# A change to a kernel

A Trainium2 kernel in raw Bass. Each change is traced through the code before it is run; then its result is given, and at the end why.

## The inputs

From the reference program:

~~~python
D_MODEL = 1024
BATCH = 1
SEQ = 1024
DEPTH = 1
FOX_HEADS = 8
FOX_HEAD_DIM = 64
FOX_WIDTH = FOX_HEADS * FOX_HEAD_DIM
Q_BLOCK = 128
RWKV_HEADS = 8
RWKV_HEAD_DIM = 64
RWKV_WIDTH = RWKV_HEADS * RWKV_HEAD_DIM
DECAY_LORA = 64
AAA_LORA = 64
GATE_LORA = 128
LN_X_EPS = 64e-5
N_BRANCHES = 2
SHIFT_WIDTH = 3 * RWKV_WIDTH + DECAY_LORA + AAA_LORA + GATE_LORA
IN_SPLITS = [FOX_WIDTH, 2 * FOX_WIDTH, 3 * FOX_WIDTH, 3 * FOX_WIDTH + FOX_HEADS,
             3 * FOX_WIDTH + FOX_HEADS + SHIFT_WIDTH]
D_IN = 3 * FOX_WIDTH + FOX_HEADS + SHIFT_WIDTH + N_BRANCHES * D_MODEL
RWKV_SPLITS = [RWKV_WIDTH, 2 * RWKV_WIDTH, 3 * RWKV_WIDTH, 3 * RWKV_WIDTH + DECAY_LORA,
               3 * RWKV_WIDTH + DECAY_LORA + AAA_LORA]
N_GROUPS = 4
EXPERTS_PER_GROUP = 8
N_EXPERTS = N_GROUPS * EXPERTS_PER_GROUP
TOP_K = 2
D_EXPERT = 512
MOE_BLOCK = 128
NORM_EPS = 1e-6
kernel_name = 'fox_rwkv7_hmoe_adaln_block'
~~~

The reference program's inputs, by name, type and shape:

~~~text
x: float32 [1, 1024, 1024]
c: float32 [1, 1024]
ada_w: float32 [1, 1024, 6144]
ada_b: float32 [1, 6144]
norm1_g: float32 [1, 1024]
w_in: float32 [1, 1024, 5384]
fox_forget_b: float32 [1, 8]
shift_mu: float32 [1, 1792]
rwkv_w0: float32 [1, 512]
rwkv_w2: float32 [1, 64, 512]
rwkv_a0: float32 [1, 512]
rwkv_a2: float32 [1, 64, 512]
rwkv_g2: float32 [1, 128, 512]
rwkv_k_k: float32 [1, 512]
rwkv_k_a: float32 [1, 512]
rwkv_r_k: float32 [1, 8, 64]
ln_x_g: float32 [1, 512]
ln_x_b: float32 [1, 512]
w_out_fox: float32 [1, 512, 1024]
w_out_rwkv: float32 [1, 512, 1024]
w_o: float32 [1, 1024, 1024]
norm2_g: float32 [1, 1024]
router_group_w: float32 [1, 1024, 4]
router_group_b: float32 [1, 4]
router_expert_w: float32 [1, 1024, 32]
router_expert_b: float32 [1, 32]
exp_w1: float32 [1, 32, 1024, 512]
exp_w3: float32 [1, 32, 1024, 512]
exp_w2: float32 [1, 32, 512, 1024]
final_g: float32 [1024]
~~~

## The kernel

This version passes the check below. Parts that the changes do not touch are left out, as marked.

~~~python
from contextlib import ExitStack
import numpy as np
import concourse.bass as bass
from concourse import mybir
F32 = mybir.dt.float32
F32R = mybir.dt.float32r
I32 = mybir.dt.int32
ALU = mybir.AluOpType
ACT = mybir.ActivationFunctionType
AX = mybir.AxisListType
P = 128
D = 1024
S = 1024
TT = S // P
KT = D // P
H = 8
HD = 64
W = H * HD
NC5 = 512
LORA = 64
GLORA = 128
SHIFT = 3 * W + 2 * LORA + GLORA
COL_V = 2 * W
COL_F = 3 * W
COL_R = COL_F + H
COL_G = COL_R + SHIFT
CHUNK = 64
# ... lines 28 to 31 left out
EPS = 1e-6
LN_EPS = 64e-5
EXPM05 = float(np.exp(-0.5))
OVERFLOW_BLOCKS = 2 * S // P
BLOCKS = E + OVERFLOW_BLOCKS
# ... lines 37 to 43 stand in the diff
    def __init__(self, nc, ctx):
        self.nc = nc
        self.pool = [ctx.enter_context(nc.semaphore(f"stage_{i}")) for i in range(self.POOL)]
        self.lasting = {n: ctx.enter_context(nc.semaphore(n)) for n in LASTING + SOFTWARE_DMA}
# ... lines 48 to 52 left out
    def next_stage(self, stage):
        used = [self.pool[i].num for i in range(len(self.names))]
        self.names = {}
        assert used == list(range(used[0], used[0] + len(used)))
        with self.nc.Block(f"{stage}_cleared") as block:
            @block.gpsimd
            def _(pool):
                pool.sem_clear(range(used[0], used[0] + len(used)))
class Ring:
    def __init__(self, sig, ring, ins):
        self.sig, self.ring = sig, ring
        ada = ins["ada_w"][0].rearrange("(p k) n -> p k n", k=KT)
        w_in = ins["w_in"][0].rearrange("(k p) n -> p k n", p=P)
# ... lines 66 to 70 left out
        self.order = mod[:4]
        for i, c in enumerate(self.proj):
            self.order += [c] + mod[4 + i:5 + i] if i < 8 else [c]
        self.turn = {(kind, j): i for i, (kind, j, _) in enumerate(self.order)}
    def load(self, sp, turns):
        for i in turns:
            src = self.order[i][2]
            if i >= 2:
                sp.wait_ge(self.sig("ring_used"), i - 1)
            sp.dma_start(self.ring[:, i % 2, :, 0:src.shape[2]], src).then_inc(self.sig(f"chunk_in{i % 2}"), 16)
    def arrived(self, eng, i):
        eng.wait_ge(self.sig(f"chunk_in{i % 2}"), 16 * (i // 2 + 1))
    def accumulate(self, nc, dve, link, j, c_silu, dst):
# ... lines 84 to 91 left out
        last.then_inc(self.sig("ring_used"), 1)
        dve.wait_ge(self.sig("ring_used"), i + 1)
class Link:
    def __init__(self, eng, sem, start=0):
        self.eng, self.sem, self.n = eng, sem, start
    def __call__(self, ins):
# ... lines 98 to 209 stand in the diff
        nc.tensor.matmul(out, a_hi, b_hi, start=(i == 0), stop=False)
# ... lines 211 to 237 stand in the diff
            return slice(32 * (j % 4), 32 * (j % 4) + 1), (j - 4) // 4
        SUM_BEFORE = 9
        def bc_bank(i):
# ... lines 241 to 247 stand in the diff
            sp.wait_ge(sig("ncum_out"), 16)
            sp.wait_ge(sig("ncum_lo_out"), 16)
            for e in range(2):
# ... lines 251 to 256 stand in the diff
            pool.wait_ge(sig("ncum_lo"), 1)
            for j in range(4, 12):
                row, place = bias_place(j)
                pool.dma_start(f_work[row, place, :], ins["ada_b"][:, j * NC5:(j + 1) * NC5]).then_inc(sig("bias_in"), 16)
            for b in range(3):
                pool.wait_ge(sig(f"qk_out{b}"), 16 * ((16 + 2 - b) // 3))
            pool.dma_start(mu_bc, ins["shift_mu"].partition_broadcast(P).rearrange("p a n -> p (a n)")).then_inc(sig("mu_in"), 16)
            for m in range(RWKV_TILES + 1):
                if m < RWKV_TILES:
                    i, cols, n = rwkv_part(m)
# ... lines 267 to 271 left out
                if m >= 1:
                    i, cols, n = rwkv_part(m - 1)
                    pool.wait_ge(sig("shift_sum"), m)
                    pool.dma_start(dram["p_mix"][i * P:(i + 1) * P, cols], shifted[:, (m - 1) % 2, 0:n]).then_inc(sig(f"mix_out{(m - 1) % 2}"), 16)
# ... lines 276 to 278 left out
        def _(dve):
            link = Link(dve, sig("dve_link_p"))
            tt, stt, ts = nc.vector.tensor_tensor, nc.vector.scalar_tensor_tensor, nc.vector.tensor_scalar
# ... lines 282 to 289 stand in the diff
                if m == 0:
                    dve.wait_ge(sig("mu_in"), 16)
                dve.wait_ge(sig(f"prev_in{m % 2}"), 16 * (m // 2 + 1))
                tt(new, new, cur, ALU.subtract).then_inc(sig("shift_diff"), 1)
                dve.wait_ge(sig("shift_diff"), m + 1)
# ... lines 295 to 303 stand in the diff
            for half in range(2):
                dve.wait_ge(sig("f_abs"), half + 1)
                ts(f_min, bank[half][0:H, :], f_b[:], 0.0, ALU.add, ALU.min).then_inc(sig("f_min"), 1)
                dve.wait_ge(sig("f_ln"), half + 1)
                dve.wait_ge(sig("f_min"), half + 1)
                tt(f_min, f_abs, f_min, ALU.subtract).then_inc(sig("f_neg"), 1)
                dve.wait_ge(sig("f_neg"), half + 1)
                nc.vector.tensor_tensor_scan(ncum[:, half, :], const["ones"][0:H, 0:1].to_broadcast([H, NC5]), f_min, ncum[:, 0, NC5 - 1:NC5] if half else 0.0,
                                             ALU.mult, ALU.add).then_inc(sig("ncum"), 1)
# ... lines 313 to 315 left out
            for j in range(len(proj)):
                kind, num, _ = proj[j]
                for i in range(8):
                    fill = 8 * j + i
# ... lines 320 to 330 left out
                if j == 7:
                    dve.wait_ge(sig("bias_in"), 16 * 8)
                    for m in range(4, 12):
                        row, place = bias_place(m)
# ... lines 335 to 343 left out
        def _(act):
            def high(j):
                kind, num, src = proj[j]
                i, n = weights.turn[kind, num], src.shape[2]
# ... lines 348 to 356 stand in the diff
                act.wait_ge(sig("f_full"), half + 1)
                if half:
                    act.wait_ge(sig("f_neg"), 1)
                nc.scalar.activation(f_abs, bank[half][0:H, :], ACT.Abs, bias=f_b[:]).then_inc(sig("f_abs"), 1)
                act.wait_ge(sig("f_abs"), half + 1)
                nc.scalar.activation(f_abs, f_abs, ACT.Exp, scale=-1.0).then_inc(sig("f_exp"), 1)
# ... lines 363 to 370 left out
            staged, out3 = 0, [0, 0, 0]
            for j, (kind, num, src) in enumerate(proj):
                n = src.shape[2]
                if j == SUM_BEFORE:
                    for i in range(8):
                        act.wait_ge(sig("bc_full"), i + 1)
                        nc.scalar.activation(mod_dst(4 + i), bc_bank(i), ACT.Copy).then_inc(sig("bc_evac"), 1)
                for i in range(8):
                    fill = 8 * j + i
                    ps = bank[2 + fill % 4]
                    act.wait_ge(sig("proj_full"), fill + 1)
# ... lines 382 to 395 stand in the diff
                        nc.scalar.activation(stage[:, b, 0:n], ps[:, 0:n], ACT.Sigmoid if kind == "gate" else ACT.Copy).then_inc(sig("proj_evac"), 1)
                        act.wait_ge(sig("proj_evac"), fill + 1)
                        rows = slice(i * P, (i + 1) * P)
                        dst = {"v": lambda: dram["v"][rows, :],
                               "rwkv": lambda: dram["p_rwkv"][1 + i * P:1 + (i + 1) * P, num * NC5:num * NC5 + n],
                               "gate": lambda: dram["gates"][rows, num * NC5:num * NC5 + n]}[kind]()
                        act.dma_start(dst, stage[:, b, 0:n]).then_inc(sig(f"staged_out{b}"), 16)
                        staged += 1
                    if i == 1 and j >= 1 and j + 1 < len(proj):
                        high(j + 1)
            for b in range(3):
                act.wait_ge(sig(f"staged_out{b}"), 16 * ((staged + 2 - b) // 3))
                act.wait_ge(sig(f"qk_out{b}"), 16 * ((16 + 2 - b) // 3))
# ... lines 409 to 419 stand in the diff
                    pe.wait_ge(sig("mod_biased"), 8)
                    for i in range(8):
                        if i >= 4:
# ... lines 423 to 441 stand in the diff
    rows = slice((2 * j + e) * HD, (2 * j + e + 1) * HD)
    into = lambda dst, src: sp.dma_start(dst.bitcast(F32), src).then_inc(sig(f"qk_in{e}{j % 2}"), 16)
    for part in range(2):
        half = slice(part * HD, (part + 1) * HD)
        into(places[half, 0, e, :], dram["qk"][0, part, rows, :])
        into(places[half, 1, e, :], dram["qk"][1, 0, rows, :])
# ... lines 448 to 450 left out
def attend(nc, sig, bank, const, keep, ins, dram, ready, qk_even):
    psum = const["psum"]
    PAIRS = H // 2
    HALF = TT // 2
# ... lines 455 to 457 left out
    with ExitStack() as ctx:
        sb = lambda name, shape, dt=F32: ctx.enter_context(nc.sbuf_tensor(name, shape, dt))
# ... lines 460 to 469 left out
        block = ctx.enter_context(nc.Block("attend"))
# ... lines 471 to 476 left out
        def tiles(n, part):
# ... lines 478 to 513 left out
        def _(pool):
            nc.gpsimd.memset(causal[:], 0.0).then_inc(sig("att_const"), 1)
            pool.wait_ge(sig("att_const"), 1)
            nc.gpsimd.affine_select(out=causal[:], in_=causal[:], compare_op=ALU.is_ge, fill=NEG, base=0,
                                    pattern=[[-1, P]], channel_multiplier=1).then_inc(sig("att_const"), 1)
            pool.wait_ge(sig("att_const"), 2)
            prepare_recur(nc, pool, sig, const, ready)
        @block.tensor
        def _(pe):
# ... lines 523 to 541 left out
            def flip(e, part):
# ... lines 543 to 553 left out
                        last = nc.tensor.transpose(bank[4 + part][:, i * P:(i + 1) * P], probs[:, e, n % 2, k * P:(k + 1) * P], const["ident"][:])
# ... lines 555 to 582 left out
        def _(act):
            def exponent(e):
                def piece(n):
# ... lines 586 to 590 left out
                    nc.scalar.activation(probs[:, e, n % 2, 0:width(n)], scores(e)[:, 0:width(n)], ACT.Exp,
                                         bias=neg_max[:, e, n:n + 1], accum_out=row_sum[:, e, n:n + 1]).then_inc(sig(f"probs{e}"), 1)
# ... lines 593 to 642 left out
    ends = np.cumsum([0, 2 * 2 * W, 2 * (2 * LORA + GLORA), W])
    rk, lo, lora_w = (flat[:, int(a):int(b)] for a, b in zip(ends, ends[1:]))
    sb = lambda name, shape, dt=F32: ctx.enter_context(nc.sbuf_tensor(name, shape, dt))
# ... lines 646 to 671 left out
    link = Link(pool, sig("pool_link_a"))
    tri, ident_c, up_mask, low_mask, grow, wide = (ready[n] for n in ("tri", "ident_c", "up_mask", "low_mask", "grow", "wide"))
    tt = nc.gpsimd.tensor_tensor
    def select(ap, pattern, cm, base, op):
        link(nc.gpsimd.affine_select(out=ap, in_=ap, compare_op=op, fill=0.0, base=base,
                                     pattern=pattern, channel_multiplier=cm))
# ... lines 678 to 689 left out
    HALF = CHUNK // 2
# ... lines 691 to 704 left out
    ident = const["ident"]
    PAIRS = H // 2
    with ExitStack() as ctx:
        sb = lambda name, shape: ctx.enter_context(nc.sbuf_tensor(name, shape, F32))
# ... lines 709 to 737 left out
        block = ctx.enter_context(nc.Block("recur"))
# ... lines 739 to 761 left out
        def arrived(eng, t):
            eng.wait_ge(sig(f"cur_in{t % 2}"), 32 * ((t + 1) // 2))
# ... lines 764 to 773 left out
            def load(t):
                rows_t = slice(t * P, (t + 1) * P)
                if t >= 2:
                    sp.wait_ge(sig("tm"), 4 * (t - 1))
                    sp.wait_ge(sig("bonus"), t - 1)
                if t >= 4:
                    sp.wait_ge(sig("y_full"), 2 * (t - 3))
                sp.dma_start(rk[:, t % 2, :], dram["p_mix"][rows_t, 0:2 * W]).then_inc(sig(f"cur_in{t % 2}"), 16)
                sp.dma_start(v[:, t % 4, :], dram["p_mix"][rows_t, 2 * W:3 * W]).then_inc(sig(f"cur_in{t % 2}"), 16)
# ... lines 783 to 802 left out
                nc.gpsimd.tensor_tensor(norm_k[:], norm_k[:], const["neghalf"][:], ALU.pow).then_inc(sig("kk_rn"), 1)
            def y_norm(t):
                pool.wait_ge(sig("y_var"), t + 1)
                nc.gpsimd.tensor_tensor(norm_y[:], norm_y[:], const["neghalf"][:], ALU.pow).then_inc(sig("y_rstd"), 1)
# ... lines 807 to 1308 left out
    ident, psum = const["ident"], const["psum"]
    WK = W // P
    with ExitStack() as ctx:
        sb = lambda name, shape, dt=F32: ctx.enter_context(nc.sbuf_tensor(name, shape, dt))
# ... lines 1313 to 1317 left out
        block = ctx.enter_context(nc.Block("blend"))
        @block.sync
        def _(sp):
            def load(t):
                b = t % 2
                rows = slice(t * P, (t + 1) * P)
                if t >= 2:
                    sp.wait_ge(sig("o_fox_lo"), t - 1)
                    sp.wait_ge(sig("o_flipped"), t - 1)
                sp.dma_start(o_in[:, b, 1, :], dram["o_rwkv"][rows, :]).then_inc(sig(f"o_rwkv_in{b}"), 16)
                sp.dma_start(o_in[:, b, 0, :].rearrange("p (k t) -> p k t", t=P),
                             dram["o_fox_t"][:, rows].rearrange("(k p) t -> p k t", p=P)).then_inc(sig(f"o_fox_in{b}"), 16)
# ... lines 1330 to 1349 left out
            def flip(t):
                pe.wait_ge(sig(f"o_rwkv_in{t % 2}"), 16 * (t // 2 + 1))
                if t >= 2:
                    pe.wait_ge(sig("o_rwkv_lo"), t - 1)
                for k in range(WK):
                    last = nc.tensor.transpose(bank[t % 2][:, k * P:(k + 1) * P], o_in[:, t % 2, 1, k * P:(k + 1) * P], ident[:])
                last.then_inc(sig("o_flipped"), 1)
# ... lines 1357 to 1390 left out
            def high(t):
                b = t % 2
                if t >= 2:
                    act.wait_ge(sig("branches_full"), 2 * (t - 1))
                act.wait_ge(sig(f"o_fox_in{b}"), 16 * (t // 2 + 1))
                copy(o_r[:, b, 0, 0, :], o_in[:, b, 0, :], "o_fox_hi")
                act.wait_ge(sig("o_flipped"), t + 1)
                copy(o_r[:, b, 1, 0, :], bank[b], "o_rwkv_hi")
# ... lines 1399 to 1415 left out
            def low(t):
                b = t % 2
                dve.wait_ge(sig("o_fox_hi"), t + 1)
                tt(o_r[:, b, 0, 1, :], o_in[:, b, 0, :], o_r[:, b, 0, 0, :].bitcast(F32), ALU.subtract).then_inc(sig("o_fox_lo"), 1)
                dve.wait_ge(sig("o_rwkv_hi"), t + 1)
                tt(o_r[:, b, 1, 1, :], bank[b], o_r[:, b, 1, 0, :].bitcast(F32), ALU.subtract).then_inc(sig("o_rwkv_lo"), 1)
# ... lines 1422 to 1447 left out
    ident, psum = const["ident"], const["psum"]
    mod_bc, logits = keep["mod_bc"], keep["logits"]
    GE = G + E
    with ExitStack() as ctx:
        sb = lambda name, shape, dt=F32: ctx.enter_context(nc.sbuf_tensor(name, shape, dt))
# ... lines 1453 to 1456 left out
        x_in = sb("ow_x", [P, 2, D])
# ... lines 1458 to 1463 left out
        block = ctx.enter_context(nc.Block("outward"))
        @block.sync
        def _(sp):
            for t in range(TT):
                if t >= 2:
                    sp.wait_ge(sig("x_mid"), t - 1)
                sp.dma_start(x_in[:, t % 2, :], ins["x"][0, t * P:(t + 1) * P, :]).then_inc(sig(f"ow_x_in{t % 2}"), 16)
                if t == 0:
                    sp.dma_start(w_route[:, :, 0:G], ins["router_group_w"][0].rearrange("(p k) n -> p k n", k=KT)).then_inc(sig("w_route_in"), 16)
                    sp.dma_start(w_route[:, :, G:GE], ins["router_expert_w"][0].rearrange("(p k) n -> p k n", k=KT)).then_inc(sig("w_route_in"), 16)
                    sp.dma_start(b_route[:, 0:G], ins["router_group_b"].partition_broadcast(P).rearrange("p a n -> p (a n)")).then_inc(sig("b_route_in"), 16)
                    sp.dma_start(b_route[:, G:GE], ins["router_expert_b"].partition_broadcast(P).rearrange("p a n -> p (a n)")).then_inc(sig("b_route_in"), 16)
# ... lines 1476 to 1479 left out
                nc.gpsimd.tensor_tensor(ms[:, t:t + 1], ms[:, t:t + 1], const["neghalf"][:, 0:1], ALU.pow).then_inc(sig("ow_rstd"), 1)
# ... lines 1481 to 1512 left out
            def flip(t):
                pe.wait_ge(sig("h_mid"), t + 1)
                if t >= 1:
                    pe.wait_ge(sig("h_t"), t)
                for k in range(KT):
                    last = nc.tensor.transpose(psum[:, 4 * NC5 + k * P:4 * NC5 + (k + 1) * P], h_mid[:, t % 2, k * P:(k + 1) * P], ident[:])
                last.then_inc(sig("h_flipped"), 1)
# ... lines 1520 to 1543 left out
            def high(t):
                if t >= 2:
                    act.wait_ge(sig("w_o_full"), t - 1)
                copy(m_r[:, t % 2, 0], mixed_t[:, :, t * P:(t + 1) * P], "m_hi")
# ... lines 1548 to 1567 left out
            def low(t):
                dve.wait_ge(sig("m_hi"), t + 1)
                tt(m_r[:, t % 2, 1], mixed_t[:, :, t * P:(t + 1) * P], m_r[:, t % 2, 0].bitcast(F32), ALU.subtract).then_inc(sig("m_lo"), 1)
# ... lines 1571 to 1602 left out
    psum = const["psum"]
    BIG = 1024.0
    with ExitStack() as ctx:
        sb = lambda name, shape, dt=F32: ctx.enter_context(nc.sbuf_tensor(name, shape, dt))
        ones = sb("rt_ones", [P, P])
        before = sb("rt_before", [P, P])
# ... lines 1609 to 1617 left out
        place = sb("rt_place", [P, 2, 2, TT])
# ... lines 1619 to 1627 left out
        both = sb("rt_both", [P, TT, E])
# ... lines 1629 to 1644 left out
        block = ctx.enter_context(nc.Block("route"))
# ... lines 1646 to 1650 left out
        def _(sp):
            prefetch_weights(nc, sp, sig, keep, ins)
# ... lines 1653 to 1666 left out
        def _(act):
            act.wait_ge(sig("rt_gshift"), 1)
            nc.scalar.activation(gexp[:], gexp[:], ACT.Exp).then_inc(sig("rt_gexp"), 1)
            act.wait_ge(sig("rt_ratio"), 1)
            nc.scalar.activation(best[:, 1, :], best[:, 1, :], ACT.Exp).then_inc(sig("rt_ratio_exp"), 1)
# ... lines 1672 to 1685 left out
            nc.tensor.transpose(bank[3][:, 0:BLOCKS], by_block[:], const["ident"][0:BLOCKS, 0:BLOCKS]).then_inc(sig("pairs_flipped"), 1)
# ... lines 1687 to 1788 left out
def experts(nc, sig, bank, const, keep, ins, dram, out):
    psum, ident = const["psum"], const["ident"]
# ... lines 1791 to 1793 left out
    with ExitStack() as ctx:
        sb = lambda name, shape, dt=F32: ctx.enter_context(nc.sbuf_tensor(name, shape, dt))
        x_in = sb("ex_x", [P, 2, D])
# ... lines 1797 to 1810 left out
        mod_bc, pair_w = keep["mod_bc"], keep["pair_w"]
        block = ctx.enter_context(nc.Block("experts"))
# ... lines 1813 to 1859 left out
                nc.gpsimd.tensor_tensor(spare[:], const["neghalf"][:, 0:1], const["neghalf"][:, 0:1], ALU.mult)
# ... lines 1861 to 1892 left out
                nc.gpsimd.tensor_tensor(ms[:, t:t + 1], ms[:, t:t + 1], const["neghalf"][:, 0:1], ALU.pow).then_inc(sig("cb_rstd"), 1)
# ... lines 1894 to 2016 left out
        def _(dve):
            def low(out, whole, high):
                return nc.vector.tensor_tensor(out, whole, high.bitcast(F32), ALU.subtract)
            def x_lo(par, pair):
                dve.wait_ge(sig(f"x_hi{par}"), pair + 1)
                parts = [x_t[:, par, i].rearrange("p k t -> p (k t)") for i in range(2)]
# ... lines 2023 to 2032 left out
            def slot(blk, before, behind):
# ... lines 2034 to 2051 left out
                parts = [hid_t[:, par, i].rearrange("p k t -> p (k t)") for i in range(2)]
# ... lines 2053 to 2056 left out
            tt, stt, ts = nc.vector.tensor_tensor, nc.vector.scalar_tensor_tensor, nc.vector.tensor_scalar
# ... lines 2058 to 2075 left out
        def _(pool):
            nc.gpsimd.memset(const["ident"][:], 0.0).then_inc(sig("const_set"), 1)
            nc.gpsimd.memset(const["ones"][:], 1.0).then_inc(sig("const_set"), 1)
            nc.gpsimd.memset(const["neghalf"][:], -0.5).then_inc(sig("const_set"), 1)
            pool.wait_ge(sig("const_set"), 1)
            nc.gpsimd.affine_select(out=const["ident"][:], in_=const["ident"][:], compare_op=ALU.not_equal, fill=1.0,
                                    base=0, pattern=[[-1, P]], channel_multiplier=1).then_inc(sig("const_set"), 1)
            pool.wait_ge(sig("const_set"), 4)
def build(nc, ins, out):
    dram = {
        "p_rwkv": nc.dram_tensor("p_rwkv", (S + 1, SHIFT), F32, kind="Internal").ap(),
        "p_mix": nc.dram_tensor("p_mix", (S, SHIFT), F32, kind="Internal").ap(),
        "qk": nc.dram_tensor("qk", (2, 2, W, S), F32, kind="Internal").ap(),
# ... lines 2089 to 2092 left out
        "gates": nc.dram_tensor("gates", (S, 2 * D), F32, kind="Internal").ap(),
        "x_mid": nc.dram_tensor("x_mid", (S, D), F32, kind="Internal").ap(),
        "h_mid": nc.dram_tensor("h_mid", (S, D), F32, kind="Internal").ap(),
        "pair_rows": nc.dram_tensor("pair_rows", (2 * S, D), F32, kind="Internal").ap(),
    }
    with ExitStack() as ctx:
        sig = Signals(nc, ctx)
        psum = ctx.enter_context(nc.psum_tensor("psum", [P, 8 * NC5], F32))
        bank = [psum[:, i * NC5:(i + 1) * NC5] for i in range(8)]
        sb = lambda name, shape, dt=F32: ctx.enter_context(nc.sbuf_tensor(name, shape, dt))
        const = {"ident": sb("ident", [P, P]), "ones": sb("ones", [P, P]), "neghalf": sb("neghalf", [P, H]), "psum": psum}
        keep = {"mod_bc": sb("mod_bc", [P, 5, D])}
        keep["c_silu"] = sb("c_silu", [P, KT])
        shared = {}
        for name, shape, dt in (("w_ring", [P, 2, KT, NC5], F32), ("qk_even", [P, 4, 2, S], F32R), ("tm_fm", [P, 2 * KT * NC5], F32),
                                ("mixed_t", [P, KT, S], F32), ("w2", [P, 2, FE // P, D], F32)):
            with nc.sbuf_tensor(name, shape, dt) as tensor:
# ... lines 2110 to 2112 left out
        keep["logits"] = keep["mod_bc"][:, 4, 0:TT * (G + E)].rearrange("p (t e) -> p t e", e=G + E)
        constants(nc, sig, const)
        sig.next_stage("constants")
        with ExitStack() as early:
            sbe = lambda name, shape, dt=F32: early.enter_context(nc.sbuf_tensor(name, shape, dt))
            keep["h_hi"] = sbe("h_hi", [P, KT, S], F32R)
# ... lines 2119 to 2128 stand in the diff
                ready = recur_buffers(nc, inner, raw)
                attend(nc, sig, bank, const, keep, ins, dram, ready, keep["qk_even"])
                sig.next_stage("attend")
                recur(nc, sig, bank, const, keep, ins, ready, raw, dram, shared["tm_fm"])
                sig.next_stage("recur")
# ... lines 2134 to 2165 left out
~~~

## The check

Each version is built for the chip and then run in the instruction-level simulator with its race detector on. The run must end, and the outputs must be finite and agree with the reference within bounds. A version can fail by a data race, a semaphore race, a deadlock, NaN or inf, wrong values, a read of memory that it has not written, or a refusal by the build. The simulator fills memory that was never written with NaN and refuses most reads of bytes that still belong to an earlier tile.

## Change 1, to the kernel above

~~~diff
--- before.py
+++ after.py
@@ -37,7 +37,7 @@
 ROWS = BLOCKS * P
 LASTING = ("chunk_in0", "chunk_in1", "ring_used", "raw_in0", "raw_in1", "raw_in2", "raw_in3",
            "w13_in00", "w13_in01", "w13_in10", "w13_in11", "w2_in0", "w2_in1", "qk_in00", "qk_in01", "qk_in10", "qk_in11")
-SOFTWARE_DMA = ("g1_in", "adab_in", "fb_in", "wf_in", "g2_in", "zrow_out", "mu_in", "prev_in0", "prev_in1", "mix_out0", "mix_out1", "x_mid_out0", "x_mid_out1",
+SOFTWARE_DMA = ("fb_in", "g2_in", "zrow_out", "mu_in", "prev_in0", "prev_in1", "mix_out0", "mix_out1", "x_mid_out0", "x_mid_out1",
                 "h_mid_out0", "h_mid_out1", "bias_in", "x_in_e0", "x_in_e1", "y_out0", "y_out1")
 class Signals:
     POOL = 100
@@ -98,112 +98,6 @@
         self.n += 1
         ins.then_inc(self.sem, 1)
         self.eng.wait_ge(self.sem, self.n)
-def modulate(nc, sig, bank, const, keep, ins, dram, weights):
-    h_hi, h_lo, c_silu = keep["h_hi"], keep["h_lo"], keep["c_silu"]
-    HALF = TT // 2
-    with ExitStack() as ctx:
-        sb = lambda name, shape, dt=F32: ctx.enter_context(nc.sbuf_tensor(name, shape, dt))
-        x_in = sb("x_in", [P, TT, D])
-        acc = sb("mod_acc", [P, 2, D])
-        full = sb("h_full", [P, 3, NC5])
-        sq = sb("x_sq", [P, D])
-        c_col = sb("c_col", [P, KT])
-        g1_col = sb("g1_col", [P, KT])
-        b_col = sb("b_col", [P, 2 * KT])
-        cols = sb("mod_cols", [P, 2 * KT])
-        ss = sb("ss", [P, TT])
-        zero = sb("zero_row", [1, SHIFT])
-        block = ctx.enter_context(nc.Block("modulate"))
-        @block.sync
-        def _(sp):
-            sp.dma_start(c_col[:], ins["c"][0].rearrange("(p k) -> p k", k=KT)).then_inc(sig("c_in"), 16)
-            for t in range(TT):
-                sp.dma_start(x_in[:, t, :], ins["x"][0, t * P:(t + 1) * P, :]).then_inc(sig(f"x_in{t}"), 16)
-                if t < 2:
-                    weights.load(sp, [t])
-            weights.load(sp, range(2, 6))
-        @block.gpsimd
-        def _(pool):
-            pool.dma_start(g1_col[:], ins["norm1_g"][0].rearrange("(k p) -> p k", p=P), allow_slow_non_contiguous=True).then_inc(sig("g1_in"), 16)
-            pool.dma_start(b_col[:], ins["ada_b"][0, 0:2 * D].rearrange("(k p) -> p k", p=P), allow_slow_non_contiguous=True).then_inc(sig("adab_in"), 16)
-            pool.dma_start(keep["w_f"][:], ins["w_in"][0].rearrange("(k p) n -> p k n", p=P)[:, :, COL_F:COL_R]).then_inc(sig("wf_in"), 16)
-            nc.gpsimd.memset(zero[:], 0.0).then_inc(sig("zrow"), 1)
-            pool.wait_ge(sig("zrow"), 1)
-            pool.dma_start(dram["p_rwkv"][0:1, :], zero[:]).then_inc(sig("zrow_out"), 16)
-            for t in range(TT):
-                pool.wait_ge(sig("x_ms"), t + 1)
-                nc.gpsimd.tensor_tensor(ss[:, t:t + 1], ss[:, t:t + 1], const["neghalf"][:, 0:1], ALU.pow).then_inc(sig("x_rstd"), 1)
-            pool.wait_ge(sig("zrow_out"), 16)
-            pool.wait_ge(sig("wf_in"), 16)
-        @block.vector
-        def _(dve):
-            link = Link(dve, sig("dve_link_a"))
-            tt, stt, ts = nc.vector.tensor_tensor, nc.vector.scalar_tensor_tensor, nc.vector.tensor_scalar
-            dve.wait_ge(sig("c_sig"), 1)
-            link(tt(c_silu[:], c_silu[:], c_col[:], ALU.mult))
-            for t in range(TT):
-                dve.wait_ge(sig("x_ss"), t + 1)
-                ts(ss[:, t:t + 1], ss[:, t:t + 1], 1.0 / D, EPS, ALU.mult, ALU.add).then_inc(sig("x_ms"), 1)
-                dve.wait_ge(sig("x_rstd"), t + 1)
-                ts(x_in[:, t, :], x_in[:, t, :], ss[:, t:t + 1], None, ALU.mult).then_inc(sig("xn_ready"), 1)
-                if t % 2 == 1:
-                    j = t // 2
-                    weights.accumulate(nc, dve, link, j, c_silu, acc[:, j // 2, (j % 2) * NC5:(j % 2 + 1) * NC5])
-                    nc.vector.engine_nop().then_inc(sig("mod_acc"), 1)
-            dve.wait_ge(sig("mod_cols"), 1)
-            dve.wait_ge(sig("g1_in"), 16)
-            dve.wait_ge(sig("adab_in"), 16)
-            link(tt(cols[:], bank[0][:, 0:2 * KT], b_col[:], ALU.add))
-            stt(out=cols[:, KT:2 * KT], in0=cols[:, KT:2 * KT], scalar=1.0, in1=g1_col[:], op0=ALU.add, op1=ALU.mult).then_inc(sig("cols_ready"), 1)
-            dve.wait_ge(sig("cols_ready"), 1)
-            for n in range(2 * KT):
-                k, half = n // 2, n % 2
-                dve.wait_ge(sig("h_hi"), n + 1)
-                if half == 0:
-                    if k >= 1:
-                        dve.wait_ge(sig("h_lo"), n - 1)
-                    ts(full[:, 0, :], bank[1 + n % 4], cols[:, KT + k:KT + k + 1], cols[:, k:k + 1], ALU.mult, ALU.add).then_inc(sig("h_full0"), 1)
-                dve.wait_ge(sig(f"h_full{half}"), k + 1)
-                part = h_lo[:, k, half * NC5:(half + 1) * NC5]
-                tt(part, full[:, (1 + k % 2) if half else 0, :], h_hi[:, k, half * NC5:(half + 1) * NC5].bitcast(F32), ALU.subtract).then_inc(sig("h_lo"), 1)
-            dve.wait_ge(sig("h_lo"), 2 * KT)
-        @block.scalar
-        def _(act):
-            act.wait_ge(sig("c_in"), 16)
-            nc.scalar.activation(c_silu[:], c_col[:], ACT.Sigmoid).then_inc(sig("c_sig"), 1)
-            for t in range(TT):
-                act.wait_ge(sig(f"x_in{t}"), 16)
-                if t >= 1:
-                    act.wait_ge(sig("x_ss"), t)
-                nc.scalar.activation(sq[:], x_in[:, t, :], ACT.Square, accum_out=ss[:, t:t + 1]).then_inc(sig("x_ss"), 1)
-            act.wait_ge(sig("cols_ready"), 1)
-            for n in range(2 * KT):
-                k, half = n // 2, n % 2
-                act.wait_ge(sig("x_flipped"), n + 1)
-                nc.scalar.activation(h_hi[:, k, half * NC5:(half + 1) * NC5], bank[1 + n % 4], ACT.Identity,
-                                     scale=cols[:, KT + k:KT + k + 1], bias=cols[:, k:k + 1]).then_inc(sig("h_hi"), 1)
-                if half == 1:
-                    if k >= 2:
-                        act.wait_ge(sig("h_lo"), n - 3)
-                    nc.scalar.activation(full[:, 1 + k % 2, :], bank[1 + n % 4], ACT.Identity,
-                                         scale=cols[:, KT + k:KT + k + 1], bias=cols[:, k:k + 1]).then_inc(sig("h_full1"), 1)
-        @block.tensor
-        def _(pe):
-            for i in range(2 * KT):
-                if i % 4 == 0:
-                    pe.wait_ge(sig("mod_acc"), i // 4 + 1)
-                last = nc.tensor.matmul(bank[0][:, i:i + 1], acc[:, i // KT, (i % KT) * P:(i % KT + 1) * P], const["ones"][:, 0:1],
-                                        start=True, stop=True)
-            last.then_inc(sig("mod_cols"), 1)
-            pe.wait_ge(sig("xn_ready"), TT)
-            for n in range(2 * KT):
-                k, half = n // 2, n % 2
-                if n >= 4:
-                    pe.wait_ge(sig(f"h_full{half}"), (n - 4) // 2 + 1)
-                for t in range(HALF):
-                    last = nc.tensor.transpose(bank[1 + n % 4][:, t * P:(t + 1) * P],
-                                               x_in[:, half * HALF + t, k * P:(k + 1) * P], const["ident"][:])
-                last.then_inc(sig("x_flipped"), 1)
 def matmul3(nc, out, pairs):
     n = len(pairs)
     for i, ((a_hi, a_lo), (b_hi, b_lo)) in enumerate(pairs):
@@ -211,27 +105,55 @@
         nc.tensor.matmul(out, a_hi, b_lo, start=False, stop=False)
         last = nc.tensor.matmul(out, a_lo, b_hi, start=False, stop=(i == n - 1))
     return last
-def project(nc, sig, bank, const, keep, ins, dram, weights):
+def front(nc, sig, bank, const, keep, ins, dram, weights):
     h_hi, h_lo, c_silu, mod_bc, ring, w_f = (keep[n] for n in ("h_hi", "h_lo", "c_silu", "mod_bc", "ring", "w_f"))
     proj = weights.proj
+    HALF = TT // 2
+    CHUNKS = 4
+    BY_DVE = 6
+    BLOCKS_OF = NC5 // P
+    ZERO_ROWS = 7
     with ExitStack() as ctx:
         sb = lambda name, shape, dt=F32: ctx.enter_context(nc.sbuf_tensor(name, shape, dt))
-        w_hi = sb("w_hi", [P, 2, KT, NC5], F32R)
-        w_lo = sb("w_lo", [P, 2, KT, NC5], F32R)
+        def over(*specs):
+            with ExitStack() as place:
+                return [place.enter_context(nc.sbuf_tensor(name, shape, dt)) for name, shape, dt in specs]
+        w_even = sb("w_even", [P, 2, KT, NC5], F32R)
+        x_in, = over(("x_in", [P, TT, D], F32))
+        w_odd = sb("w_odd", [P, 2, KT, NC5], F32R)
+        w_hi, w_lo = ([w[:, i] for w in (w_even, w_odd)] for i in range(2))
         stage = sb("stage", [P, 3, NC5])
+        full, sq = over(("h_full", [P, 4, NC5], F32), ("x_sq", [P, D], F32))
         stage_r = sb("stage_r", [P, 3, 2, NC5], F32R)
         wf_r = sb("wf_r", [P, 2, KT, H], F32R)
         f_b = sb("f_b", [H, 1])
+        acc, = over(("mod_acc", [P, CHUNKS, NC5], F32))
         f_work = sb("f_work", [P, 2, NC5])
         f_abs, f_min = f_work[0:H, 0, :], f_work[0:H, 1, :]
         ncum = sb("ncum_sb", [H, 2, NC5])
+        zero = stage[0:ZERO_ROWS, 0, 0:SHIFT // ZERO_ROWS]
+        small = mod_bc[:, 3, :]
+        ends = np.cumsum([0, KT, 3 * KT, 2 * KT, TT, P])
+        c_col, gb_col, cols, ss, gb_rows = (small[:, int(i):int(j)] for i, j in zip(ends, ends[1:]))
+        gb_rows = gb_rows[0:3 * KT, :]
         after_qk = stage_r[:].bitcast(F32).rearrange("p a b n -> p (a b n)")
         mu_bc, shifted = after_qk[:, 0:SHIFT], after_qk[:, SHIFT:SHIFT + 2 * NC5].rearrange("p (b n) -> p b n", b=2)
-        block = ctx.enter_context(nc.Block("project"))
+        block = ctx.enter_context(nc.Block("front"))
+        def by_dve(n):
+            return n % 2 == 0
+        def flip_bank(n):
+            return bank[1 + n % 7] if n < KT else bank[6 + n % 2]
+        def flip_reader(n):
+            return n - 7 if n == 7 else n - 3 if n < KT + 2 else n - 2
+        def w_of(parts, j):
+            return parts[j % 2]
         V_TILES, RWKV_TILES = TT, TT * -(-SHIFT // NC5)
         def rwkv_part(m):
             num, i = m // TT, m % TT
             return i, slice(num * NC5, min((num + 1) * NC5, SHIFT)), min((num + 1) * NC5, SHIFT) - num * NC5
+        def qk_part(j, i):
+            f, half = (i % 4, i // 4) if j == 0 else (i // 2, i % 2)
+            return slice(f * P, (f + 1) * P), slice(half * NC5, (half + 1) * NC5)
         def mod_dst(j):
             return mod_bc[:, (j - 4) // 2, (j % 2) * NC5:(j % 2 + 1) * NC5]
         def bias_place(j):
@@ -241,7 +163,19 @@
             return bank[(0, 1, 6, 7)[i % 4]]
         @block.sync
         def _(sp):
-            weights.load(sp, range(6, len(weights.order)))
+            def load_x(tiles):
+                for t in tiles:
+                    sp.dma_start(x_in[:, t, :], ins["x"][0, t * P:(t + 1) * P, :]).then_inc(sig(f"x_in{t}"), 16)
+            sp.dma_start(c_col, ins["c"][0].rearrange("(p k) -> p k", k=KT)).then_inc(sig("c_in"), 16)
+            weights.load(sp, range(1))
+            sp.dma_start(gb_rows[0:2 * KT, :], ins["ada_b"][0, 0:2 * D].rearrange("(k p) -> k p", p=P)).then_inc(sig("gb_in"), 16)
+            sp.dma_start(gb_rows[2 * KT:3 * KT, :], ins["norm1_g"][0].rearrange("(k p) -> k p", p=P)).then_inc(sig("gb_in"), 16)
+            weights.load(sp, range(1, 2))
+            load_x(range(2))
+            weights.load(sp, range(2, CHUNKS))
+            load_x(range(2, TT))
+            sp.dma_start(w_f[:], ins["w_in"][0].rearrange("(k p) n -> p k n", p=P)[:, :, COL_F:COL_R]).then_inc(sig("wf_in"), 16)
+            weights.load(sp, range(CHUNKS, len(weights.order)))
             sp.wait_ge(sig("ring_used"), len(weights.order))
             for b in range(3):
                 sp.wait_ge(sig(f"qk_out{b}"), 16 * ((16 + 2 - b) // 3))
@@ -251,6 +185,12 @@
                 load_head(sp, sig, dram, keep["qk_even"], 0, e)
         @block.gpsimd
         def _(pool):
+            nc.gpsimd.memset(zero, 0.0).then_inc(sig("zrow"), 1)
+            pool.wait_ge(sig("zrow"), 1)
+            pool.dma_start(dram["p_rwkv"][0:1, :].rearrange("a (r n) -> (a r) n", r=ZERO_ROWS), zero).then_inc(sig("zrow_out"), 16)
+            for t in range(TT):
+                pool.wait_ge(sig("x_ms"), t + 1)
+                nc.gpsimd.tensor_tensor(ss[:, t:t + 1], ss[:, t:t + 1], const["neghalf"][:, 0:1], ALU.pow).then_inc(sig("x_rstd"), 1)
             pool.dma_start(f_b[:], ins["fox_forget_b"][0].rearrange("(h a) -> h a", a=1)).then_inc(sig("fb_in"), 16)
             pool.dma_start(mod_bc[:, 4, :], ins["norm2_g"].partition_broadcast(P).rearrange("p a n -> p (a n)")).then_inc(sig("g2_in"), 16)
             pool.wait_ge(sig("ncum_out"), 16)
@@ -282,8 +222,8 @@
             def split(j):
                 kind, num, src = proj[j]
                 i, n = weights.turn[kind, num], src.shape[2]
-                dve.wait_ge(sig("w_hi"), j + 1)
-                tt(w_lo[:, j % 2, :, 0:n], ring[:, i % 2, :, 0:n], w_hi[:, j % 2, :, 0:n].bitcast(F32), ALU.subtract).then_inc(sig("ring_used"), 1)
+                dve.wait_ge(sig("w_hi"), j)
+                tt(w_of(w_lo, j)[:, :, 0:n], ring[:, i % 2, :, 0:n], w_of(w_hi, j)[:, :, 0:n].bitcast(F32), ALU.subtract).then_inc(sig("ring_used"), 1)
             def shift(m):
                 i, cols, n = rwkv_part(m)
                 new, cur = shifted[:, m % 2, 0:n], stage[:, (V_TILES + m) % 3, 0:n]
@@ -295,9 +235,83 @@
                 tt(new, new, mu_bc[:, cols], ALU.mult).then_inc(sig("shift_scaled"), 1)
                 dve.wait_ge(sig("shift_scaled"), m + 1)
                 tt(new, new, cur, ALU.add).then_inc(sig("shift_sum"), 1)
+            def accumulate(j):
+                weights.arrived(dve, j)
+                link(ts(acc[:, j, :], ring[:, j % 2, 0, :], c_silu[:, 0:1], None, ALU.mult))
+                for k in range(1, BY_DVE):
+                    last = stt(out=acc[:, j, :], in0=ring[:, j % 2, k, :], scalar=c_silu[:, k:k + 1], in1=acc[:, j, :], op0=ALU.mult, op1=ALU.add)
+                    if k < BY_DVE - 1:
+                        link(last)
+                last.then_inc(sig("mod_acc"), 1)
+            def mean_square(t):
+                dve.wait_ge(sig("x_ss"), t + 1)
+                ts(ss[:, t:t + 1], ss[:, t:t + 1], 1.0 / D, EPS, ALU.mult, ALU.add).then_inc(sig("x_ms"), 1)
+            def normalize(t):
+                dve.wait_ge(sig("x_rstd"), t + 1)
+                ts(x_in[:, t, :], x_in[:, t, :], ss[:, t:t + 1], None, ALU.mult).then_inc(sig("xn_ready"), 1)
+            def low(n):
+                k, half = n % KT, n // KT
+                dve.wait_ge(sig("h_hi"), n + 1)
+                if by_dve(n):
+                    ts(full[:, 2 * (n // 2 % 2), :], flip_bank(n), cols[:, KT + k:KT + k + 1], cols[:, k:k + 1], ALU.mult, ALU.add).then_inc(sig("h_full0"), 1)
+                dve.wait_ge(sig(f"h_full{n % 2}"), n // 2 + 1)
+                part = slice(half * NC5, (half + 1) * NC5)
+                tt(h_lo[:, k, part], full[:, 2 * (n // 2 % 2) + n % 2, :], h_hi[:, k, part].bitcast(F32), ALU.subtract).then_inc(sig("h_lo"), 1)
+            def split_first(piece):
+                ks = slice(2 * piece, 2 * piece + 2)
+                dve.wait_ge(sig("w0_hi"), piece + 1)
+                last = tt(w_lo[0][:, ks, :], ring[:, weights.turn["q", 0] % 2, ks, :], w_hi[0][:, ks, :].bitcast(F32), ALU.subtract)
+                last.then_inc(sig("w0_lo"), 1)
+                if piece == KT // 2 - 1:
+                    dve.wait_ge(sig("w0_lo"), KT // 2)
+                    nc.vector.engine_nop().then_inc(sig("ring_used"), 1)
+            dve.wait_ge(sig("c_sig"), 1)
+            tt(c_silu[:], c_silu[:], c_col, ALU.mult).then_inc(sig("c_silu"), 1)
+            dve.wait_ge(sig("c_silu"), 1)
+            accumulate(0)
+            dve.wait_ge(sig("gb_flipped"), 1)
+            nc.vector.tensor_copy(gb_col, bank[0][:, 4 * KT:7 * KT]).then_inc(sig("gb_col"), 1)
+            accumulate(1)
+            mean_square(0)
+            mean_square(1)
+            normalize(0)
+            normalize(1)
+            accumulate(2)
+            accumulate(3)
+            mean_square(2)
+            mean_square(3)
+            normalize(2)
+            normalize(3)
+            dve.wait_ge(sig("mod_cols"), 1)
+            dve.wait_ge(sig("gb_col"), 1)
+            tt(cols, bank[0][:, 0:2 * KT], gb_col[:, 0:2 * KT], ALU.add).then_inc(sig("cols_biased"), 1)
+            dve.wait_ge(sig("cols_biased"), 1)
+            tt(cols, bank[0][:, 2 * KT:4 * KT], cols, ALU.add).then_inc(sig("cols_sum"), 1)
+            dve.wait_ge(sig("cols_sum"), 1)
+            stt(out=cols[:, KT:2 * KT], in0=cols[:, KT:2 * KT], scalar=1.0, in1=gb_col[:, 2 * KT:3 * KT], op0=ALU.add, op1=ALU.mult).then_inc(sig("cols_ready"), 1)
+            dve.wait_ge(sig("cols_ready"), 1)
+            low(0)
+            low(1)
+            mean_square(4)
+            low(2)
+            normalize(4)
+            mean_square(5)
+            low(3)
+            normalize(5)
             dve.wait_ge(sig("wf_hi"), 1)
             tt(wf_r[:, 1], w_f[:], wf_r[:, 0].bitcast(F32), ALU.subtract).then_inc(sig("wf_lo"), 1)
-            split(0)
+            low(4)
+            mean_square(6)
+            low(5)
+            normalize(6)
+            mean_square(7)
+            low(6)
+            normalize(7)
+            low(7)
+            for piece in range(KT // 2):
+                split_first(piece)
+            for n in range(KT, 2 * KT):
+                low(n)
             weights.accumulate(nc, dve, link, 4, c_silu, mod_dst(4))
             split(1)
             dve.wait_ge(sig("fb_in"), 16)
@@ -348,9 +362,47 @@
                 weights.arrived(act, i)
                 if j >= 2:
                     act.wait_ge(sig("proj_full"), 8 * (j - 1))
-                nc.scalar.activation(w_hi[:, j % 2, :, 0:n], ring[:, i % 2, :, 0:n], ACT.Copy).then_inc(sig("w_hi"), 1)
+                nc.scalar.activation(w_of(w_hi, j)[:, :, 0:n], ring[:, i % 2, :, 0:n], ACT.Copy).then_inc(sig("w_hi"), 1)
+            def square(t):
+                act.wait_ge(sig(f"x_in{t}"), 16)
+                if t >= 1:
+                    act.wait_ge(sig("x_ss"), t)
+                nc.scalar.activation(sq[:], x_in[:, t, :], ACT.Square, accum_out=ss[:, t:t + 1]).then_inc(sig("x_ss"), 1)
+            def features(n):
+                k, half = n % KT, n // KT
+                act.wait_ge(sig("x_flipped"), n + 1)
+                nc.scalar.activation(h_hi[:, k, half * NC5:(half + 1) * NC5], flip_bank(n), ACT.Identity,
+                                     scale=cols[:, KT + k:KT + k + 1], bias=cols[:, k:k + 1]).then_inc(sig("h_hi"), 1)
+                if not by_dve(n):
+                    if n >= 4:
+                        act.wait_ge(sig("h_lo"), n - 3)
+                    nc.scalar.activation(full[:, 2 * (n // 2 % 2) + 1, :], flip_bank(n), ACT.Identity,
+                                         scale=cols[:, KT + k:KT + k + 1], bias=cols[:, k:k + 1]).then_inc(sig("h_full1"), 1)
+            act.wait_ge(sig("c_in"), 16)
+            nc.scalar.activation(c_silu[:], c_col, ACT.Sigmoid).then_inc(sig("c_sig"), 1)
+            for t in range(HALF):
+                square(t)
+            act.wait_ge(sig("cols_ready"), 1)
+            features(0)
+            square(4)
+            features(1)
+            features(2)
+            square(5)
+            features(3)
+            act.wait_ge(sig("wf_in"), 16)
             nc.scalar.activation(wf_r[:, 0], w_f[:], ACT.Copy).then_inc(sig("wf_hi"), 1)
-            high(0)
+            features(4)
+            square(6)
+            features(5)
+            square(7)
+            features(6)
+            features(7)
+            weights.arrived(act, weights.turn["q", 0])
+            for piece in range(KT // 2):
+                ks = slice(2 * piece, 2 * piece + 2)
+                nc.scalar.activation(w_hi[0][:, ks, :], ring[:, weights.turn["q", 0] % 2, ks, :], ACT.Copy).then_inc(sig("w0_hi"), 1)
+            for n in range(KT, 2 * KT):
+                features(n)
             high(1)
             act.wait_ge(sig("fb_in"), 16)
             for half in range(2):
@@ -382,14 +434,19 @@
                     if kind in ("q", "k"):
                         if fill >= 3:
                             act.wait_ge(sig(f"qk_out{fill % 3}"), 16 * (fill // 3))
+                        else:
+                            act.wait_ge(sig("h_lo"), 2 * KT)
                         nc.scalar.activation(stage_r[:, fill % 3, 0, :], ps, ACT.Copy, scale=HD ** -0.5 if kind == "q" else 1.0).then_inc(sig("proj_evac"), 1)
                         act.wait_ge(sig("qk_lo"), fill + 1)
-                        dst = dram["qk"][j, :, (i // 2) * P:(i // 2 + 1) * P, (i % 2) * NC5:(i % 2 + 1) * NC5]
+                        f, tok = qk_part(j, i)
+                        dst = dram["qk"][j, :, f, tok]
                         act.dma_start(dst.rearrange("a p n -> p a n"), stage_r[:, fill % 3].bitcast(F32)).then_inc(sig(f"qk_out{fill % 3}"), 16)
                     else:
                         b = staged % 3
                         if staged >= 3:
                             act.wait_ge(sig(f"staged_out{b}"), 16 * (staged // 3))
+                        if staged == 0:
+                            act.wait_ge(sig("zrow_out"), 16)
                         m = staged - 3 - V_TILES
                         if 0 <= m < RWKV_TILES:
                             act.wait_ge(sig("shift_sum"), m + 1)
@@ -409,11 +466,62 @@
             act.wait_ge(sig("ncum_lo_out"), 16)
         @block.tensor
         def _(pe):
-            pe.wait_ge(sig("wf_lo"), 1)
-            for half in range(2):
+            def direct(j):
+                weights.arrived(pe, j)
+                for i in range(BLOCKS_OF):
+                    for k in range(BY_DVE, KT):
+                        col = j * BLOCKS_OF + i
+                        nc.tensor.matmul(bank[0][:, col:col + 1], ring[:, j % 2, k, i * P:(i + 1) * P], c_silu[:, k:k + 1],
+                                         start=(k == BY_DVE), stop=(k == KT - 1))
+            def summed(j):
+                pe.wait_ge(sig("mod_acc"), j + 1)
+                for i in range(BLOCKS_OF):
+                    col = 2 * KT + j * BLOCKS_OF + i
+                    last = nc.tensor.matmul(bank[0][:, col:col + 1], acc[:, j, i * P:(i + 1) * P], const["ones"][:, 0:1], start=True, stop=True)
+                    if i == 0:
+                        last.then_inc(sig("ring_used"), 1)
+                if j == CHUNKS - 1:
+                    last.then_inc(sig("mod_cols"), 1)
+            def flip(n):
+                k, half = n % KT, n // KT
+                pe.wait_ge(sig("xn_ready"), HALF * (half + 1))
+                if n >= 7:
+                    m = flip_reader(n)
+                    pe.wait_ge(sig("h_hi"), m + 1)
+                    pe.wait_ge(sig(f"h_full{m % 2}"), m // 2 + 1)
+                for t in range(HALF):
+                    last = nc.tensor.transpose(flip_bank(n)[:, t * P:(t + 1) * P], x_in[:, half * HALF + t, k * P:(k + 1) * P], const["ident"][:])
+                last.then_inc(sig("x_flipped"), 1)
+            def forget(half):
                 tok = slice(half * NC5, (half + 1) * NC5)
+                pe.wait_ge(sig("h_lo"), KT * (half + 1))
+                pe.wait_ge(sig("wf_lo"), 1)
                 matmul3(nc, bank[half][0:H, :], [((wf_r[:, 0, k, :], wf_r[:, 1, k, :]), (h_hi[:, k, tok], h_lo[:, k, tok]))
                                                  for k in range(KT)]).then_inc(sig("f_full"), 1)
+            def first_queries(i):
+                f, tok = qk_part(0, i)
+                for k in range(KT):
+                    if i == 0 and k % 2 == 0:
+                        pe.wait_ge(sig("w0_lo"), k // 2 + 1)
+                    out = bank[2 + i % 4]
+                    nc.tensor.matmul(out, w_hi[0][:, k, f], h_hi[:, k, tok], start=(k == 0), stop=False)
+                    nc.tensor.matmul(out, w_hi[0][:, k, f], h_lo[:, k, tok], start=False, stop=False)
+                    last = nc.tensor.matmul(out, w_lo[0][:, k, f], h_hi[:, k, tok], start=False, stop=(k == KT - 1))
+                    if i < 2 and k % 2 == 1 and KT + 2 + 4 * i + k // 2 < 2 * KT:
+                        flip(KT + 2 + 4 * i + k // 2)
+                last.then_inc(sig("proj_full"), 1)
+            pe.wait_ge(sig("gb_in"), 32)
+            nc.tensor.transpose(bank[0][:, 4 * KT:7 * KT], gb_rows, const["ident"][0:3 * KT, 0:3 * KT]).then_inc(sig("gb_flipped"), 1)
+            pe.wait_ge(sig("c_silu"), 1)
+            for j in range(CHUNKS):
+                direct(j)
+                summed(j)
+            for n in range(KT + 2):
+                flip(n)
+            forget(0)
+            for i in range(4):
+                first_queries(i)
+            forget(1)
             for j, (kind, num, src) in enumerate(proj):
                 n = src.shape[2]
                 if j == SUM_BEFORE:
@@ -423,19 +531,21 @@
                             pe.wait_ge(sig("bc_evac"), i - 3)
                         nc.tensor.matmul(bc_bank(i), const["ones"][:], mod_dst(4 + i), start=True, stop=True).then_inc(sig("bc_full"), 1)
                 pe.wait_ge(sig("ring_used"), weights.turn[kind, num] + 1)
-                for i in range(8):
+                for i in range(0 if j else 4, 8):
                     fill = 8 * j + i
                     if fill >= 4:
                         pe.wait_ge(sig("proj_evac"), fill - 3)
                         if fill - 4 < 16:
                             pe.wait_ge(sig("qk_lo"), fill - 3)
                     ps = bank[2 + fill % 4]
+                    if fill == 4:
+                        pe.wait_ge(sig("h_lo"), 2 * KT)
                     if kind in ("q", "k"):
-                        f, tok = slice((i // 2) * P, (i // 2 + 1) * P), slice((i % 2) * NC5, (i % 2 + 1) * NC5)
-                        pairs = [((w_hi[:, j % 2, k, f], w_lo[:, j % 2, k, f]), (h_hi[:, k, tok], h_lo[:, k, tok])) for k in range(KT)]
+                        f, tok = qk_part(j, i)
+                        pairs = [((w_of(w_hi, j)[:, k, f], w_of(w_lo, j)[:, k, f]), (h_hi[:, k, tok], h_lo[:, k, tok])) for k in range(KT)]
                     else:
                         tok = slice(i * P, (i + 1) * P)
-                        pairs = [((h_hi[:, k, tok], h_lo[:, k, tok]), (w_hi[:, j % 2, k, 0:n], w_lo[:, j % 2, k, 0:n])) for k in range(KT)]
+                        pairs = [((h_hi[:, k, tok], h_lo[:, k, tok]), (w_of(w_hi, j)[:, k, 0:n], w_of(w_lo, j)[:, k, 0:n])) for k in range(KT)]
                     matmul3(nc, ps[:, 0:n], pairs).then_inc(sig("proj_full"), 1)
 KB = HD + 2
 def load_head(sp, sig, dram, places, j, e):
@@ -2119,10 +2229,8 @@
             keep["h_lo"] = sbe("h_lo", [P, KT, S], F32R)
             keep["w_f"] = sbe("w_f", [P, KT, H])
             weights = Ring(sig, keep["ring"], ins)
-            modulate(nc, sig, bank, const, keep, ins, dram, weights)
-            sig.next_stage("modulate")
-            project(nc, sig, bank, const, keep, ins, dram, weights)
-            sig.next_stage("project")
+            front(nc, sig, bank, const, keep, ins, dram, weights)
+            sig.next_stage("front")
         with ExitStack() as mid:
             raw = mid.enter_context(nc.sbuf_tensor("raw", [P, KT, D], F32))
             with ExitStack() as inner:
~~~

### Trace

1. The diff, in order.
- `SOFTWARE_DMA` loses `g1_in`, `adab_in`, `wf_in`.
- `modulate` is removed; `project` becomes `front`, with one block and one semaphore stage.
- New layout: `x_in` under `w_odd`; `h_full` and `x_sq` under `stage_r`; `mod_acc` under `f_work`/`ncum`; small columns in `mod_bc[:, 3, :]`; `zero` in `stage`.
- SP loads c, bias rows, x, `w_f` and the ring. Pool writes the zero row and raises to the power.
- DVE: `accumulate`, `low`, `split_first`, and a copy of `gb_col` from bank 0. ACT: `square`, `features`, `w0_hi` pieces.
- PE: bias-row transpose, `direct`, `summed`, `flip`, `forget`, `first_queries`. Block 0 of proj starts at i=4.
- The caller runs one stage.

2. Overlays, in bytes per partition. `x_in` is 8*1024*4 = 32768 and `w_odd` is 2*8*512*4 = 32768. `h_full` 8192 plus `x_sq` 4096 equals `stage_r` 12288. `mod_acc` 8192 equals `f_work` 4096 plus `ncum` 4096. Nothing reaches a later tensor. Small columns end at 8, 32, 48, 56, 184, inside 1024.

3. Are the old bytes dead when reused? `high(1)` writes `w_odd` after `features(15)`, which waited `x_flipped` 16, so all transposes of `x_in` are done. Fills 0 to 2 wait `h_lo` 16 before writing `stage_r`; that covers the `full` reads, and `x_sq` through `x_ss`. ACT writes `f_abs` after `f_full`, behind every PE read of `acc`. Slot 3 of `mod_bc` is next written by modulation chunk 10, long after `low(15)`. Closed.

4. Ring counts. Turns 0 to 3 release with the first matmul of `summed(j)`, after `direct(j)` on the same queue and after `mod_acc` j+1; the Trainium skill's tensor-engine page says matmuls complete in program order. Values are 1 to 4. Turn 4 (q0) releases by the DVE `engine_nop` after `w0_lo` 4, value 5; DVE has passed `mod_cols`, so PE's four came first. `weights.accumulate` of chunk 4 is turn 5 and waits 6; split(1) is turn 6 and gives 7, which PE waits for. Load 2 waits 1, load 3 waits 2, load 4 waits 3. No wait has two candidate increments.

5. Could SP, ACT, DVE and PE lock? x0 and x1 are queued before load 2, so `square(0)` and `square(1)` run. Load 3 needs `ring_used` 2, so `mod_acc` 2, and `accumulate(1)` precedes `mean_square(0)`. The x2 to x7 loads follow with no waits. `mean_square(4)` needs `square(4)`, which follows only `features(0)`. `flip(8)` needs `xn_ready` 8; `normalize(7)` follows `low(6)`, and `flip(6)`, `flip(7)` are earlier. `flip(10)`, inside the first query group at k=1, needs `low(8)`, after four split pieces, none needing that group. The last is `flip(15)` at i=1, k=3. It runs.

6. Bank reuse in the flips. n=0..6 use banks 1..7; n=7 uses bank 1 and waits for reader 0. n=8 uses bank 6, reader 5: `h_hi` 6, `h_full1` 3. n=9 uses bank 7, reader 6. n=10 uses bank 6, reader 8. n=15 uses bank 7, reader 13. Queries use banks 2 to 5 after `h_lo` 8; `forget(0)` uses bank 0, `forget(1)` bank 1 after `h_lo` 16. DVE reads a flip bank only after `h_hi`, so never beside ACT. Closed.

7. `full` slots are n mod 4. ACT writing n=5 waits `h_lo` 2, which is `low(1)`. DVE writing n=4 follows its own read in `low(0)`; in between it waited `h_full0` 2 for a later DVE instruction, and that queue is strict FIFO. Closed.

8. Zero row: 1792/7 = 256 columns fit the 512 of `stage`. ACT waits `zrow_out` before the first staged write, and its later `p_rwkv` stores follow that wait. The consumer's wait in the `prev_in` load lies in left-out lines. `wf_in` is waited by ACT, and DVE reads `w_f` behind `wf_hi`.

9. Bias rows: 16 plus 8 rows written, `gb_in` 32 waited, transpose [24,128] to bank 0 columns 32:56. Direct columns are 0:16, summed 16:32. Each group with start closes before the next opens, so clearing bits loses no sum. Values are right, and each add has one PSUM input.

10. Who else uses bank 0 while `gb_col` is read? DVE runs `accumulate(0)`, whose last instruction raises `mod_acc` to 1, then `dve.wait_ge(sig("gb_flipped"), 1)`, then `tensor_copy(gb_col, bank[0][:, 4 * KT:7 * KT])`. PE, after raising `gb_flipped`, waits only for `c_silu` 1 and chunk 0, then writes bank 0 columns 0:4 in `direct(0)`; `summed(0)` waits `mod_acc` 1 and writes columns 16:20.

11. Is there an edge from the copy to those matmuls? The copy raises `gb_col`, and the only waiter is `dve.wait_ge(sig("gb_col"), 1)`, on DVE itself. PE never waits for it before `summed(0)`. The `mod_acc` increment lets PE start four matmuls in bank 0, and DVE, behind `accumulate(0)`, goes on to the copy from bank 0. Columns are disjoint, but both cover all 128 partitions. The Trainium skill's PSUM page says a TensorE write and a VectorE read in one bank and quadrant at once collide even at disjoint columns, and that guarding must be by bank. The edge for the transpose's data exists; the edge for the bank does not. `direct(1)` may meet the copy as well.

12. Weighing. Ring counts, overlays, flip banks and progress close. The fault left is the unordered pair in bank 0: the `gb_col` copy on DVE against `summed(0)` on PE. It comes early, before any later stage. The forecast is a report of a PSUM bank conflict; the doubt is whether the detector works by bank, since the bytes themselves are disjoint and the values would come out right.

Verdict before the run: it fails with a data race (chance of passing: 40 in 100).

### Result

The version failed with a data race.

~~~text
PsumBankConflict: PSUM bank conflict (core 0): DVE READ(psum) and the earlier PE WRITE(psum) both use PSUM bank 0, partitions 0-31, and nothing orders them: the earlier instruction is PE instruction #9 and engine DVE is only synchronized with PE instructions through #1.
Prior Instruction I-1575 :  PE Matmult out=[dt.float32@psum_set+3:[[4096, 128], [1, 1]]] in=[dt.float32@c_silu_set+7:[[8, 128], [1, 1]], dt.float32@w_ring_set+3968:[[8192, 128], [1, 128]]] start_tensor_calc=False stop_tensor_calc=True tile_size=(128, 128) tile_position=(0, 0) 
Current Instruction I-379 : DVE TensorCopy wait:S[stage_28]>=1 out=[dt.float32@mod_bc_set+3080:[[5120, 128], [1, 24]]] in=[dt.float32@psum_set+32:[[4096, 128], [1, 24]]]  update:S[stage_29]++1
~~~

## Trying a fix

Steps 10 and 11 found this. PE instruction #9 is the last matmul of `direct(0)`; #1, all that DVE is synchronized with, is the bias transpose. The reader is the copy that raises `gb_col`. PE must wait for that increment before `direct(0)`, since waiting before `summed(0)` is too late.

~~~diff
--- before.py
+++ after.py
@@ -514,4 +514,5 @@
             nc.tensor.transpose(bank[0][:, 4 * KT:7 * KT], gb_rows, const["ident"][0:3 * KT, 0:3 * KT]).then_inc(sig("gb_flipped"), 1)
             pe.wait_ge(sig("c_silu"), 1)
+            pe.wait_ge(sig("gb_col"), 1)
             for j in range(CHUNKS):
                 direct(j)
~~~

Every bank 0 matmul of `direct` and `summed` now follows the copy, and DVE reads the sums only after `mod_cols`. The wait makes no cycle: before the copy DVE needs `c_silu`, chunk 0 and the transpose, none of which needs `direct(0)`. `gb_col` is raised once, so no count shifts. The remaining doubt is a later fault, in the overlays or in the two engines raising `ring_used`, which this early stop could have hidden. Chance of passing: 82 in 100.

The patched version passed the check.

The pass confirms that the missing edge was the fault; the patched version was not run on a chip. The patch cures it and keeps the change's layout, but `direct(0)` no longer overlaps `accumulate(0)`, behind which the copy stands. "PE must wait for that increment before `direct(0)`" is too strong: the transpose and copy could use bank 7, whose next writer, `flip(6)`, waits `xn_ready` 4, raised after the copy.

## Why change 1 failed

The deciding rule is on the Trainium skill's PSUM page: accesses of two engines are kept apart by bank and quadrant, and overlapping ones raise `PSUM_COLLISION`, disjoint columns included. Before the change `b_col` and `g1_col` came by DMA into SBUF, so DVE read bank 0 only after `mod_cols`. A chip is exposed whenever the copy and a bank 0 matmul overlap, most plainly with `summed(0)`.

The trace in hindsight. Steps 10 and 11 decided it: `gb_col` was waited for by DVE alone. Step 12 is false in one point: "The fault left is the unordered pair in bank 0: the `gb_col` copy on DVE against `summed(0)` on PE". The reported pair has a matmul of `direct(0)` instead, which step 10 had listed and step 11 does not name; one missing edge left both open. The result settles the doubt about the detector: it works by bank and partition range, not by columns. Step 8 left the consumer's wait for the zero row to left-out lines. The patched version passed, so this check found no second fault behind the first.

To carry over. When a result is parked in spare columns of a PSUM bank that PE goes on filling, check that each further PE write to that bank in the same 32-partition quadrants is ordered with the other engine's read, before it or after it, not merely that the columns differ.
